# A change to a kernel

A Trainium2 kernel in raw Bass. Each change is traced through the code before it is run; then its result is given, and at the end why.

## The inputs

From the reference program:

~~~python
D_MODEL = 1024
BATCH = 1
SEQ = 256
DEPTH = 2
N_EVEN = (DEPTH + 1) // 2
N_ODD = DEPTH // 2
D_PLE = 256
D_FF = 2816
EPS = 1e-6
N_NORMS = 5
NEG_BIG = -1e30
F_MIN = 1e-6
LB_MAX = 0.999
A_HEADS = 8
A_HEAD_DIM = 64
A_WIDTH = A_HEADS * A_HEAD_DIM
A_CHUNK = 128
B_HEADS = 4
B_KEY_DIM = 128
B_VAL_DIM = 128
B_KW = B_HEADS * B_KEY_DIM
B_VW = B_HEADS * B_VAL_DIM
B_CHUNK = 64
EVEN_IN = 2 * A_WIDTH + 2 * B_KW + 2 * B_VW
EVEN_OUT = A_WIDTH + B_VW
C_HEADS = 8
C_NOPE = 128
C_ROPE = 64
C_V = 128
C_QK = C_NOPE + C_ROPE
Q_LORA = 384
KV_LORA = 256
ODD_IN = Q_LORA + KV_LORA + C_ROPE
ATTN_BLOCK = 128
ROPE_THETA = 10000.0
ATTN_SCALE = C_QK ** -0.5
DEPTH_2 = 1
ATTN_HEADS = 6
ATTN_HEAD_DIM = 64
ATTN_WIDTH = ATTN_HEADS * ATTN_HEAD_DIM
MOBA_BLOCK = 256
MOBA_TOPK = 3
MOBA_QUERY_CHUNK = 64
SSD_HEADS = 6
SSD_HEAD_DIM = 64
SSD_WIDTH = SSD_HEADS * SSD_HEAD_DIM
SSD_GROUPS = 2
SSD_STATE = 128
SSD_CONV = 4
SSD_CHUNK = 128
XBC_WIDTH = SSD_WIDTH + 2 * SSD_GROUPS * SSD_STATE
def setup_inputs(seed=0):
    out = dict(first_inputs(seed))
    for name, value in second_inputs(seed + 1).items():
        if name != "x":
            out[name + "_2"] = value
    return out
def setup_inputs(seed=0):
    import zlib
    import numpy as np
    out = dict(_drawn_inputs(seed))
    spreads = {}
    factors = {'gmlp_v_norm': 8.0,
     'gmlp_b_s': 8.0,
     'hgrn_out_norm': 8.0,
     'mla_q_a_norm': 8.0,
     'mla_kv_a_norm': 8.0,
     'mla_q_norm': 8.0,
     'mla_k_norm': 8.0,
     'conv_b_2': 7.12,
     'd_skip_2': 23.657,
     'ssd_norm_2': 15.111,
     'norm_ffn_2': 2.918,
     'norm_mix_2': 3.086,
     'dt_bias_2': 2.812,
     'a_log_2': 3.428,
     'pool_scale_2': 8.0}
    for name, (base, spread) in spreads.items():
        noise = np.random.default_rng([zlib.crc32(name.encode()), seed]).standard_normal(out[name].shape)
        drawn = base * np.exp(spread * noise) if base else spread * noise
        out[name] = __import__('jax').numpy.asarray(drawn.astype(out[name].dtype))
    for name, factor in factors.items():
        out[name] = (out[name] * factor).astype(out[name].dtype)
    return out
~~~

## The kernel

This version passes the check below. Parts that the changes do not touch are left out, as marked.

~~~python
import math
from contextlib import ExitStack
import concourse.bass as bass
from concourse import mybir
class Steps:
    def __init__(self, sem, names, calls=1):
        self.sem, self.names, self.calls, self.said = sem, names, calls, 0
    def after(self, name, call=0):
        return call * len(self.names) + self.names.index(name) + 1
    def done(self, instruction, name, call=0):
        self.said += 1
        assert self.said == self.after(name, call), (name, self.names[(self.said - 1) % len(self.names)])
        instruction.then_inc(self.sem, 1)
def build_block(nc, io, out):
    f32, f32r, i32 = mybir.dt.float32, mybir.dt.float32r, mybir.dt.int32
    ALU, ACT, AX = mybir.AluOpType, mybir.ActivationFunctionType, mybir.AxisListType
    P = 128
    T, D = io["x"].shape[1:]
    TT = T // P
    KT = D // P
    FF = io["ffn_w_gate"].shape[3]
    HC = 256
    NCH = FF // HC
    EPS = 1e-6
    assert T == 256 and D == 1024 and FF % HC == 0
    SLOT = 2048
    RING = 3
    FFN_SLOTS = 3 * NCH
# ... lines 29 to 31 left out
    for name in PLAN:
        base.append(total)
# ... lines 34 to 37 left out
    for name in PLAN:
        call_base.append([])
        bank_base.append([])
        for c, n in enumerate(FEATURES_OF[name]):
            call_base[-1].append(calls_so_far)
            bank_base[-1].append(banks_so_far)
# ... lines 44 to 48 left out
    with ExitStack() as stack:
        def sb(name, shape, dt=f32):
            return stack.enter_context(nc.sbuf_tensor(name, shape, dt))
        def sem(name):
            return stack.enter_context(nc.semaphore(name))
        SPARE = 10240
        SUM1, SUM2, SUM3, HIGH1, HIGH2, HIGH3 = (1536 + SLOT * i for i in range(6))
        MIX = 1536 + 6 * SLOT
# ... lines 57 to 62 stand in the diff
        x = sb("x_rows", [P, TT, D])
        xn = sb("xn", [P, TT, D])
# ... lines 65 to 68 left out
        prod_h = sb("prod_h", [P, 2, T], f32r)
        prod_l = sb("prod_l", [P, 2, T], f32r)
# ... lines 71 to 77 left out
        ones = sb("ones", [P, P])
        mean_sq = sb("mean_sq", [P, TT])
        rstd = sb("rstd", [P, TT])
        minus_half = sb("minus_half", [P, 16])
# ... lines 82 to 90 stand in the diff
        ssd_gain = sb("ssd_gain", [P, 384])
        pool_gain = sb("pool_gain", [P, 256])
# ... lines 93 to 102 left out
        arena = sb("arena", [P, 20552])
        ps = stack.enter_context(nc.psum_tensor("ps", [P, 8, 512], f32))
        def bank(b, w=512):
            return ps[:, b, 0:w]
# ... lines 107 to 112 left out
        weights_used = sem("weights_used")
# ... lines 114 to 120 left out
        cols_ready = sem("cols_ready")
# ... lines 122 to 127 left out
        turned = sem("turned")
# ... lines 129 to 134 left out
        prod_ready = sem("prod_ready")
        prod_turned = sem("prod_turned")
        blocks_ready = sem("blocks_ready")
        blocks_out = sem("blocks_out")
        blocks_moved = sem("blocks_moved")
        prod_high = sem("prod_high")
        prod_low = sem("prod_low")
# ... lines 142 to 144 left out
        sum_loaded = [sem(f"sum_loaded{j}") for j in range(2)]
        sum_ready, sum_high, sum_low = sem("sum_ready"), sem("sum_high"), sem("sum_low")
# ... lines 147 to 153 stand in the diff
            def __init__(self, s):
                self.sem, self.n = s, 0
# ... lines 156 to 159 left out
        act_link, dve_link, pool_link = Chain(act_chain), Chain(dve_chain), Chain(pool_chain)
# ... lines 161 to 171 left out
        for s, name in enumerate(PLAN):
# ... lines 173 to 176 left out
            if name == "hybrid":
                for j in range(2):
# ... lines 179 to 194 stand in the diff
        summed = [base[s] + PLACE["sum", g] for s, name in enumerate(PLAN) if name == "ffn" for g in PAIRS]
        spare = {base[s] + u: u for s in range(1, len(PLAN)) if PLAN[s - 1] == "ple" for u in range(2)}
# ... lines 197 to 202 left out
        def split_high(act, n):
# ... lines 204 to 209 left out
            if n in summed:
                act.wait_ge(last_sum_ready, summed.index(n) + 1)
# ... lines 212 to 217 left out
        def split_low(dve, n):
            if n < 2:
                for j, (ready, done) in enumerate(((first_high, first_low), (high_ready, split_ready))):
                    dve.wait_ge(ready, n + 1)
                    nc.vector.tensor_tensor(first_part(wl, n, j), first_part(raw, n, j), first_part(wh, n, j).bitcast(f32),
                                            ALU.subtract).then_inc(done, 1)
                return
            dve.wait_ge(high_ready, n + 1)
            nc.vector.tensor_tensor(low_of(n)[:, 0:width[n]], raw[:, n % RING, 0:width[n]],
                                    high_of(n)[:, 0:width[n]].bitcast(f32), ALU.subtract)\
              .then_inc(split_ready, 1)
        class Ahead:
            def __init__(self, split):
                self.split, self.n = split, 0
            def through(self, eng, n):
                while self.n <= min(n, total - 1):
                    self.split(eng, self.n)
                    self.n += 1
            def before(self, eng, n):
                self.through(eng, n + RING - 1)
        act_ahead, dve_ahead = Ahead(split_high), Ahead(split_low)
# ... lines 239 to 263 left out
        def project_out(pe, s, c, n, by_halves=True, rest=None, order=(0, 1, 2, 3)):
            for j in range(4):
# ... lines 266 to 270 left out
                for i, (kk, half, tt) in enumerate(pieces):
# ... lines 272 to 276 left out
                    if j == 1 and i == 3 and rest is not None:
                        rest()
                m.then_inc(weights_used, 1)
        def load_square(sp, n, w, order=(0, 1, 2, 3)):
            v = w.rearrange("(k p) n -> p k n", p=P)
            for s, b in enumerate(order):
# ... lines 283 to 289 left out
        def rows_product(pe, n, outs, first_of=None, halfway=None, after_k=None):
            for half in range(2):
                take_slot(pe, n + half)
                for kk in range(4):
                    if first_of is not None and kk % 2 == 0:
# ... lines 295 to 298 left out
                    if after_k is not None:
                        after_k(4 * half + kk)
                if half == 0 and halfway is not None:
                    halfway()
        def columns_product(pe, n, outs, w, first_of=None, halfway=None):
            for half in range(2):
                take_slot(pe, n + half)
                for kk in range(4):
                    if first_of is not None and kk % 2 == 0:
                        turned_by(pe, first_of, 0, 2 * half + kk // 2 + 1)
                    for j, o in enumerate(outs):
                        m = by_columns(o, 4 * half + kk, n + half, kk, w, j * P, half + kk == 0, half + kk == 4)
                m.then_inc(weights_used, 1)
                if half == 0 and halfway is not None:
# ... lines 313 to 403 left out
        def half_tile_dve(dve, s, tt, u, gain):
# ... lines 405 to 408 left out
            for k in range(4 * u, 4 * u + 4):
                m = nc.vector.scalar_tensor_tensor(out=htl[:, k, tt * P:(tt + 1) * P], in0=ps[:, 2 * tt + u, (k % 4) * P:(k % 4 + 1) * P],
                                                   scalar=cols[:, gain + k:gain + k + 1], in1=hth[:, k, tt * P:(tt + 1) * P].bitcast(f32),
                                                   op0=ALU.mult, op1=ALU.subtract)
            m.then_inc(cols_low, 1)
        def norm_act(act, s, gain, banks=(0, 1, 2, 3)):
# ... lines 415 to 420 left out
            elif PLAN[s] == "hybrid":
# ... lines 422 to 424 left out
            elif gain is not None:
# ... lines 426 to 452 left out
        def norm_dve(dve, s, gain, banks=(0, 1, 2, 3)):
# ... lines 454 to 459 left out
            elif PLAN[s] == "hybrid":
# ... lines 461 to 477 left out
        def rms_row_pe(pe, r, b):
            pe.wait_ge(r_steps, 3 * r + 1)
            for tt in range(TT):
                m = nc.tensor.matmul(ps[:, b, tt * P:(tt + 1) * P], ones[:, :], r_diag[:, tt, :], start=True, stop=True)
# ... lines 482 to 500 left out
        def ffn_load(sp, n, f, w_gate, w_up, w_down):
# ... lines 502 to 507 left out
            def down(slot, k0):
                v = raw_view(slot, 2, D)
                return [(v[:, j:j + 1, :], d[:, k0 + j:k0 + j + 1, :]) for j in range(2)]
            def load_far(sp, q, c):
                if q > 0:
                    sp.wait_ge(sums_used, 3 * q)
                for half, at in ((0, SUM1), (1, SUM3)):
                    v = arena[:, at:at + SLOT].rearrange("p (k n) -> p k n", k=4)
# ... lines 516 to 518 left out
            for i, (kind, c) in enumerate(ORDER):
                j = n + i
                if kind in ("a", "b"):
                    pieces = gate_up(raw_view(j, 4, 2 * HC), "ab".index(kind), c * HC)
                elif kind == "d":
                    pieces = down(j, 2 * c)
                elif kind == "b11":
                    pieces = gate_up(raw_view(j, 4, 2 * HC), 0, c * HC)
                elif kind == "b21":
                    pieces = gate_up(raw_view(j, 4, 2 * HC), 1, c * HC)
                elif kind == "b22":
# ... lines 530 to 534 left out
                elif kind != "sum":
                    if j == 2:
                        sp.wait_ge(raw_loaded[0], 32)
                    load_slot(sp, j, pieces)
                for q, g in enumerate(PAIRS):
# ... lines 540 to 546 stand in the diff
            return (1, 2) if c - 2 in PAIRS else (0, 1)
        def far(c):
            return c - 1 in PAIRS
        def mixed(j):
            return arena[:, MIX + 512 * j:MIX + 512 * (j + 1)].rearrange("p (k t) -> p k t", k=4)
        near_1, far_1 = (xn[:, t, 512:1024] for t in range(2))
        far_0 = arena[:, FAR_ROWS:FAR_ROWS + 2 * HC]
        diag = arena[:, R_DIAG:R_DIAG + TT * P].rearrange("p (t n) -> p t n", t=TT)
        def product_rows(c, tt):
            if far(c):
                return (far_0, far_1)[tt]
            if c in PAIRS:
                return (bank(0), near_1)[tt]
            return bank(gate_banks(c)[tt])
        def row_scale(c, tt):
            return 1.0 if far(c) or (c in PAIRS and tt == 1) else rstd[:, tt:tt + 1]
# ... lines 563 to 569 stand in the diff
            def gate_up(place, k, banks=(0, 1)):
                m = by_rows([bank(b) for b in banks], k, place, k % 4, 2 * HC, k == 0, k == KT - 1)
                if k % 4 == 3:
                    m.then_inc(weights_used, 1)
            def down(c, halfway=None):
                first, last, place = c == 0, c == NCH - 1, n + PLACE["d", c]
                h, l = (last_h, last_l) if last else product_home(c)
                pe.wait_ge(prod_low, f * NCH + TURN.index(c) + 1)
                take_slot(pe, place)
                pieces = [(kk, tt, half) for kk in range(2) for tt in range(TT) for half in range(2)]
                if last:
                    pieces.sort(key=lambda v: (v[1], v[2]) if s == FINAL else v[2])
                for i, (kk, tt, half) in enumerate(pieces):
                    at = kk * D + half * 512
                    m = product(bank(4 + 2 * tt + half), h[:, tt, kk * P:(kk + 1) * P], l[:, tt, kk * P:(kk + 1) * P],
                                wh[:, place % RING, at:at + 512], wl[:, place % RING, at:at + 512],
                                first and kk == 0, last and kk == 1)
                    if last and s == FINAL and i in (3, 5):
                        m.then_inc(final_ready, 1)
                    elif last and i == 3:
                        m.then_inc(half_ready, 1)
                    if halfway is not None and i == 3:
                        halfway()
                m.then_inc(weights_used, 1)
            def turn_product(b=2):
                for tt in range(TT):
                    for kk in range(2):
                        at = tt * HC + kk * P
                        m = nc.tensor.transpose(ps[:, b, at:at + P], prod[:, tt, kk * P:(kk + 1) * P], ident[:, :])
                m.then_inc(prod_turned, 1)
# ... lines 600 to 603 left out
            def first_by_features(pe):
# ... lines 605 to 626 left out
                for b in range(4):
# ... lines 628 to 631 left out
                    elif b in (0, 2) or s == 0:
# ... lines 633 to 639 left out
            def first_by_tiles(pe):
                for tt in range(TT):
# ... lines 642 to 653 left out
                            m.then_inc(weights_used, 1)
                    if tt == 0:
# ... lines 656 to 673 stand in the diff
                    w = slice(kk * 512, (kk + 1) * 512)
                    m = product(bank(b), rows_h(kk), rows_l(kk), w_h[:, w], w_l[:, w], first and kk == 0, last and kk == 3, not first)
# ... lines 676 to 682 left out
            def of_slot(kind, c):
                p = n + PLACE[kind, c]
                take_slot(pe, p)
                return wh[:, p % RING, :], wl[:, p % RING, :]
            def of_sum(high, low):
                return arena_r[:, high:high + SLOT], arena_r[:, low:low + SLOT]
# ... lines 689 to 694 stand in the diff
                pe.wait_ge(prod_ready, f * NCH + TURN.index(c - 1) + 1)
                quarter(0, *near[0], *of_slot("b11", c), True, True).then_inc(weights_used, 1)
# ... lines 697 to 699 left out
                quarter(0, *near[1], *of_slot("b21", c), False, True).then_inc(weights_used, 1)
                pe.wait_ge(sum_low, 3 * q + 3)
# ... lines 702 to 732 stand in the diff
                if s + 1 in ple_of:
# ... lines 734 to 745 stand in the diff
                for tt in tiles or product_tiles(c):
                    if far(c):
                        act.wait_ge(combined, 5 * pair_of(c - 1) + (4, 3)[tt])
                    elif c in PAIRS:
                        act.wait_ge(prod_ready, f * NCH + TURN.index(c))
                        if tt == 1:
                            act.wait_ge(combined, 5 * pair_of(c) + 5)
                    else:
                        act.wait_ge(weights_used, n + PLACE["b", c] + 1)
                    nc.scalar.activation(silu_g[:, tt, :], product_rows(c, tt)[:, 0:HC], ACT.Silu, scale=row_scale(c, tt)).then_inc(silu_ready, 1)
# ... lines 756 to 780 stand in the diff
                act.wait_ge(mix_ready, f + 1)
                nc.scalar.activation(arena_r[:, MIX_HIGH:MIX_HIGH + 4 * 512], arena[:, MIX:MIX + 4 * 512], ACT.Copy)
                v = arena_r[:, MIX_HIGH + 4 * 512:MIX_HIGH + 5 * 512].rearrange("p (k t) -> p k t", k=4)
                nc.scalar.activation(v, rows_turned[:, 4:KT, P:T], ACT.Copy).then_inc(mix_high, 1)
            def sum_high_of(c, j, high, at):
                act.wait_ge(sum_ready, 3 * pair_of(c) + j)
                nc.scalar.activation(arena_r[:, high:high + SLOT], arena[:, at:at + SLOT], ACT.Copy).then_inc(sum_high, 1)
            def evict(c, j):
                if j == 0:
                    act.wait_ge(weights_used, n + PLACE["b11", c] + 1)
# ... lines 791 to 794 left out
            def through(kind, c):
                act_ahead.through(act, n + PLACE[kind, c])
# ... lines 797 to 803 left out
            if s == 0:
                act.wait_ge(cols_turned, 2)
                nc.scalar.activation(cols[:, MIX2:ROWS_A], ps[:, 5, MIX2:ROWS_A], ACT.Copy).then_inc(cols_ready, 1)
                nc.scalar.activation(conv_cols[:, :], ps[:, 5, P:P + ROWS_B], ACT.Copy).then_inc(cols_ready, 1)
# ... lines 808 to 874 stand in the diff
            def multiply(c):
                for i, tt in enumerate(product_tiles(c)):
                    dve.wait_ge(silu_ready, TT * (f * NCH + TURN.index(c)) + i + 1)
                    m = nc.vector.scalar_tensor_tensor(out=prod[:, tt, :], in0=product_rows(c, tt)[:, HC:2 * HC], scalar=row_scale(c, tt),
                                                       in1=silu_g[:, tt, :], op0=ALU.mult, op1=ALU.mult)
# ... lines 880 to 893 stand in the diff
                                        high[:, :, :].bitcast(f32), ALU.subtract).then_inc(prod_low, 1)
            def pair_of(c):
                return len(PAIRS) * f + PAIRS.index(c)
            def row_diagonals():
                rms(dve, s)
                for tt in range(TT):
                    m = nc.vector.tensor_scalar(diag[:, tt, :], ident[:, :], rstd[:, tt:tt + 1], None, ALU.mult)
                m.then_inc(mix_diag, 1)
            def turned_rows():
                dve_link(dve, nc.vector.tensor_tensor(rows_turned, hth[:, :, :].bitcast(f32), htl[:, :, :].bitcast(f32), ALU.add))
# ... lines 904 to 910 stand in the diff
                dve_link(dve, nc.vector.tensor_tensor(mixed(1), mixed(0), a11, ALU.subtract))
                nc.vector.tensor_tensor(mixed(3), mixed(1), a12, ALU.add).then_inc(mix_ready, 1)
            def mix_low_parts():
                dve.wait_ge(mix_high, f + 1)
                nc.vector.tensor_tensor(arena_r[:, MIX:MIX + 4 * 512], arena[:, MIX:MIX + 4 * 512],
                                        arena_r[:, MIX_HIGH:MIX_HIGH + 4 * 512].bitcast(f32), ALU.subtract)
                at = MIX_HIGH + 4 * 512
                nc.vector.tensor_tensor(arena_r[:, MIX + 4 * 512:MIX + 5 * 512].rearrange("p (k t) -> p k t", k=4), rows_turned[:, 4:KT, P:T],
                                        arena_r[:, at:at + 512].bitcast(f32).rearrange("p (k t) -> p k t", k=4), ALU.subtract).then_inc(mix_low, 1)
            def raw_of(kind, c):
                p = n + PLACE[kind, c]
                dve.wait_ge(raw_loaded[p % RING], 32 * loads_through(p))
                return raw[:, p % RING, :]
            def sum_of(at):
                return arena[:, at:at + SLOT]
            def far_sum(c):
                q = pair_of(c)
                for loaded in sum_loaded:
                    dve.wait_ge(loaded, 32 * (q + 1))
                nc.vector.tensor_tensor(sum_of(SUM3), sum_of(SUM3), sum_of(SUM1), ALU.add).then_inc(sum_ready, 1)
            def near_sums(c):
                q = pair_of(c)
                w = raw_of("b11", c)
                dve.wait_ge(sum_ready, 3 * q + 1)
                dve.wait_ge(mix_low, f + 1)
                nc.vector.tensor_tensor(sum_of(SUM1), sum_of(SUM1), w, ALU.add).then_inc(sum_ready, 1)
                nc.vector.tensor_tensor(sum_of(SUM2), sum_of(SUM3), w, ALU.add).then_inc(sum_ready, 1)
            def last_sum(c):
                p = n + PLACE["sum", c]
                dve.wait_ge(split_ready, p - RING + 1)
                dve.wait_ge(sum_ready, 3 * pair_of(c) + 3)
                nc.vector.tensor_tensor(raw[:, p % RING, :], sum_of(SUM2), raw_of("b21", c), ALU.add).then_inc(last_sum_ready, 1)
            def sum_low_of(c, j, high, at):
                dve.wait_ge(sum_high, 3 * pair_of(c) + j)
                if j == 1:
                    dve.wait_ge(sum_ready, 3 * pair_of(c) + 3)
                if j == 3:
                    dve.wait_ge(last_sum_ready, pair_of(c) + 1)
                nc.vector.tensor_tensor(arena_r[:, at:at + SLOT], arena[:, at:at + SLOT], arena_r[:, high:high + SLOT].bitcast(f32),
                                        ALU.subtract).then_inc(sum_low, 1)
            def combine(c, j):
                q = 5 * pair_of(c)
                if j == 0:
                    dve.wait_ge(evicted, 2 * pair_of(c) + 2)
                    m = nc.vector.tensor_tensor(far_1, far_1, bank(3), ALU.subtract)
                elif j == 1:
                    dve.wait_ge(sums_used, 3 * pair_of(c) + 3)
                    m = nc.vector.tensor_tensor(near_1, near_1, bank(1), ALU.add)
                elif j == 2:
                    dve.wait_ge(combined, q + 2)
                    m = nc.vector.tensor_tensor(far_1, far_1, near_1, ALU.subtract)
                elif j == 3:
                    dve.wait_ge(weights_used, n + PLACE["b22", c] + 1)
                    m = nc.vector.tensor_tensor(far_0, bank(2), near_1, ALU.subtract)
                else:
                    dve.wait_ge(weights_used, n + PLACE["sum", c] + 1)
                    m = nc.vector.tensor_tensor(near_1, near_1, bank(3), ALU.add)
                m.then_inc(combined, 1)
            def through(kind, c):
                dve_ahead.through(dve, n + PLACE[kind, c])
# ... lines 971 to 976 left out
            if s == 0:
                dve.wait_ge(cols_ready, 3)
                nc.vector.tensor_tensor(lb[:, 0, :], cols[:, LB:LB + 4], cols[:, LB:LB + 4], ALU.subtract).then_inc(lb_steps, 1)
            multiply(0)
            row_diagonals()
            if s == 0:
                dve.wait_ge(lb_steps, 2)
                dve_link(dve, nc.vector.reciprocal(lb[:, 2, :], lb[:, 1, :]))
                dve_link(dve, nc.vector.tensor_tensor(lb[:, 2, :], lb[:, 2, :], lb[:, 1, :], ALU.mult))
# ... lines 986 to 1007 stand in the diff
                    combine(c, 2)
                    combine(c, 3)
                    multiply(c + 1)
# ... lines 1011 to 1053 stand in the diff
                turn_dve(dve, s + 1, 0, 2, dst=p_low, dst_h=p_high, banks=(3,))
            if s != FINAL:
                add_result(dve, s, 0.5 if f < 4 else 1.0)
        rows_turned = arena[:, SUM2:SUM2 + KT * T].rearrange("p (k t) -> p k t", k=KT)
# ... lines 1058 to 1060 left out
        last_h, last_l = hth[:, KT - 2:KT, :], htl[:, KT - 2:KT, :]
# ... lines 1062 to 1068 left out
        final_sq = arena[:, 1536:1536 + TT * D].rearrange("p (t n) -> p t n", t=TT)
        last_sq = arena[:, 4096:4097]
# ... lines 1071 to 1077 left out
        p_rows = arena[:, 0:TT * HC].rearrange("p (t n) -> p t n", t=TT)
        ple_sq = arena[:, 1536:1536 + TT * D].rearrange("p (t n) -> p t n", t=TT)
        gained = arena[:, 5120:5120 + TT * D].rearrange("p (t n) -> p t n", t=TT)
        ple_ms = arena[:, 4096:4096 + 2 * TT]
        ple_warm = arena[:, 4104:4105]
        ple_rs = arena[:, 4100:4100 + TT]
        gain_row = arena[:, 512:512 + D]
# ... lines 1085 to 1095 left out
        def ple_pe(pe, s, l):
# ... lines 1097 to 1101 left out
            for tt in range(TT):
                for kk in range(2):
                    for half in range(2):
                        c = kk * D + half * 512
                        m = product(bank(2 * tt + half), p_high[:, kk, tt * P:(tt + 1) * P], p_low[:, kk, tt * P:(tt + 1) * P],
# ... lines 1107 to 1123 left out
            for tt in range(TT):
                for j in (2, 3):
# ... lines 1126 to 1129 left out
                    for i, (kk, half) in enumerate(pieces):
# ... lines 1131 to 1145 left out
        def ple_act(act, s, l):
# ... lines 1147 to 1151 left out
            nc.scalar.activation(ple_warm, ones[:, 0:1], ACT.Sigmoid)
# ... lines 1153 to 1239 left out
        def repeated(v, axis, n):
            v = v.unsqueeze(axis)
            return v.broadcast_to([n if i == axis else d for i, d in enumerate(v.shape)])
# ... lines 1243 to 2435 left out
        def hybrid_act(act, s):
# ... lines 2437 to 2486 left out
            def row_high(j):
                act.wait_ge(HA_PE.sem, HA_PE.after(f"rows_turned{j}"))
# ... lines 2489 to 2529 left out
        def hybrid_dve(dve, s):
# ... lines 2531 to 2629 left out
            def low(k, n_k, src):
                return nc.vector.tensor_tensor(htl[:, k:k + n_k, :].rearrange("p k t -> p (k t)"), src,
                                               hth[:, k:k + n_k, :].bitcast(f32).rearrange("p k t -> p (k t)"), ALU.subtract)
# ... lines 2633 to 2712 left out
        def load_rows(q, which):
            for dst, at, v in which:
                q.dma_start(dst[at:at + v.shape[0], :], v).then_inc(gains_rows_loaded if v is PARAM_ROWS[0][2] else rows_loaded, 16)
# ... lines 2716 to 2742 left out
        def final_act(act):
            for tt, o, at, name in ((0, slice(0, D), mean_sq[:, 0:1], "0"), (1, slice(0, HD), mean_sq[:, 1:2], "1a"),
                                    (1, slice(HD, D), last_sq, "1b")):
                act.wait_ge(FIN_DVE.sem, FIN_DVE.after("sum" + name))
# ... lines 2747 to 2784 left out
        def _(pool):
# ... lines 2786 to 2792 left out
            nc.gpsimd.memset(ones[:, :], 1.0).then_inc(consts_ready, 1)
# ... lines 2794 to 2807 left out
        def _(act):
            load_rows(act, PARAM_ROWS)
            act.wait_ge(cols_turned, 1)
            nc.scalar.activation(cols[:, 0:MIX2], ps[:, 7, 0:MIX2], ACT.Copy).then_inc(cols_ready, 1)
            act.wait_ge(cols_ready, 1)
# ... lines 2813 to 2829 left out
        def _(dve):
            dve.wait_ge(cols_ready, 1)
# ... lines 2832 to 2883 left out
~~~

## The check

Each version is built for the chip and then run in the instruction-level simulator with its race detector on. The run must end, and the outputs must be finite and agree with the reference within bounds. A version can fail by a data race, a semaphore race, a deadlock, NaN or inf, wrong values, a read of memory that it has not written, or a refusal by the build. The simulator fills memory that was never written with NaN and refuses most reads of bytes that still belong to an earlier tile.

## Change 1, to the kernel above

~~~diff
--- before.py
+++ after.py
@@ -57,6 +57,7 @@
         MIX_HIGH = MIX + 5 * 4 * P
         FAR_ROWS = MIX_HIGH + 5 * 4 * P
         R_DIAG = FAR_ROWS + 2 * HC
+        MOVED = R_DIAG + TT * P
         raw = sb("raw", [P, RING, SLOT])
         wh = sb("wh", [P, RING, SLOT], f32r)
         wl = sb("wl", [P, RING, SLOT], f32r)
@@ -82,9 +83,8 @@
         p_high = sb("p_high", [P, 2, T], f32r)
         p_low = sb("p_low", [P, 2, T], f32r)
         prod_blocks = xn[:, 0, 0:512]
-        bounce = nc.dram_tensor("bounce", [P, 512], f32).ap()
+        bounce = [nc.dram_tensor(f"bounce{j}", [P, 512], f32).ap() for j in range(2)]
         prod_moved = xn[:, 1, 0:512]
-        moved_tiles = prod_moved.rearrange("p (q g t) -> p g q t", q=4, g=4)
         vnorm = sb("vnorm", [P, 512])
         onorm = sb("onorm", [P, 128])
         qk_norm = sb("qk_norm", [P, 2, 64])
@@ -147,7 +147,7 @@
         last_sum_ready = sem("last_sum_ready")
         sums_used = sem("sums_used")
         mix_diag, mix_row, mix_ready = sem("mix_diag"), sem("mix_row"), sem("mix_ready")
-        mix_high, mix_low = sem("mix_high"), sem("mix_low")
+        mix_taken, mix_high, mix_low = sem("mix_taken"), sem("mix_high"), sem("mix_low")
         evicted, combined = sem("evicted"), sem("combined")
         act_chain, dve_chain, pool_chain = sem("act_chain"), sem("dve_chain"), sem("pool_chain")
         class Chain:
@@ -179,16 +179,18 @@
                     width[base[s] + 2 + j] = 4 * 384
                     width[base[s] + 4 + j] = 4 * 262
         PAIRS = (5,)
-        ORDER = [("a", 0), ("b", 0), ("a", 1), ("b", 1), ("d", 0)]
-        waiting, c = [1], 2
-        while c < NCH - 1:
+        ORDER, waiting, c = [], [], 0
+        while c < NCH:
             if c in PAIRS:
                 ORDER += [("b11", c), ("b21", c), ("b22", c), ("d", waiting.pop(0)), ("sum", c)]
-                waiting, c = [c + 1, c], c + 2
+                waiting, c = waiting + [c + 1, c], c + 2
             else:
-                ORDER += [("a", c), ("b", c)] + [("d", w) for w in waiting]
-                waiting, c = [c], c + 1
-        ORDER += [("a", c), ("b", c)] + [("d", w) for w in waiting] + [("d", c)]
+                ORDER += [("a", c), ("b", c)]
+                if len(waiting) > 1:
+                    ORDER.append(("d", waiting.pop(0)))
+                waiting, c = waiting + [c], c + 1
+        LAST_DOWN = [ORDER[-1][1]] + waiting
+        ORDER += [("d", w) for w in waiting]
         assert len(ORDER) == FFN_SLOTS
         PLACE = {what: i for i, what in enumerate(ORDER)}
         TURN = [c for kind, c in ORDER if kind == "d"]
@@ -540,7 +542,9 @@
                     if i == PAIR_LOADS[g]:
                         sp.wait_ge(weights_used, n + 2)
                         load_far(sp, len(PAIRS) * f + q, g)
-        PAIR_LOADS = {g: (7 if q == 0 else PLACE["d", PAIRS[0]]) for q, g in enumerate(PAIRS)}
+        PAIR_LOADS = {g: max(6, PLACE["a", g - 1]) for g in PAIRS}
+        def early_low(c, k):
+            return TURN.index(c) - 2 > TURN.index(k) + 1
         def gate_banks(c):
             if c == 1:
                 return (2, 3)
@@ -563,7 +567,11 @@
         def product_tiles(c):
             return (1, 0) if far(c) else (0, 1)
         def product_home(c):
-            return (p_high, p_low) if far(c) else (prod_h, prod_l)
+            return (prod_h, prod_l) if TURN.index(c) % 2 else (p_high, p_low)
+        def moved_home(c):
+            return arena[:, MOVED:MOVED + 512] if TURN.index(c) % 2 else prod_moved
+        def moved_tiles(c):
+            return moved_home(c).rearrange("p (q g t) -> p g q t", q=4, g=4)
         def prod_tiles(v):
             return v[:, :, :].rearrange("p t (k q m) -> p (t k) q m", k=2, q=4)
         def ffn_pe(pe, n, s, f):
@@ -656,18 +664,20 @@
                         turn_tile(pe, s, 1, 0)
                         turn_tile(pe, s, 1, 1)
             def plain(c, between=None):
+                if c - 2 in PAIRS:
+                    pe.wait_ge(combined, 5 * (len(PAIRS) * f + PAIRS.index(c - 2)) + 4)
+                elif c > 1:
+                    pe.wait_ge(prod_ready, f * NCH + TURN.index(0 if c == 2 else c - 1) + 1)
                 for half, kind in enumerate("ab"):
                     take_slot(pe, n + PLACE[kind, c])
                     for kk in range(4):
                         gate_up(n + PLACE[kind, c], 4 * half + kk, gate_banks(c))
                     if half == 0 and between is not None:
                         between()
-            def turn_first():
-                pe.wait_ge(prod_ready, f * NCH + 1)
-                turn_product(0)
+            def spread_rstd():
                 pe.wait_ge(mix_diag, f + 1)
                 for tt in range(TT):
-                    m = nc.tensor.matmul(ps[:, 1, tt * P:(tt + 1) * P], ones[:, :], diag[:, tt, :], start=True, stop=True)
+                    m = nc.tensor.matmul(ps[:, 7, tt * P:(tt + 1) * P], ones[:, :], diag[:, tt, :], start=True, stop=True)
                 m.then_inc(mix_row, 1)
             def quarter(b, rows_h, rows_l, w_h, w_l, first, last):
                 for kk in range(4):
@@ -689,6 +699,7 @@
             def pair(c):
                 q = len(PAIRS) * f + PAIRS.index(c)
                 near = [of_tile(v, 0, 0) for v in (hth, htl)], [of_tile(v, 0, 1) for v in (hth, htl)]
+                pe.wait_ge(prod_ready, f * NCH + TURN.index(c - 1))
                 pe.wait_ge(mix_low, f + 1)
                 pe.wait_ge(sum_low, 3 * q + 1)
                 quarter(3, *of_mix(2), *of_sum(HIGH3, SUM3), True, True).then_inc(sums_used, 1)
@@ -702,31 +713,27 @@
                 quarter(1, *of_mix(1), *of_sum(HIGH2, SUM2), True, True).then_inc(sums_used, 1)
                 pe.wait_ge(evicted, 2 * q + 2)
                 quarter(2, *of_mix(3), *of_slot("b22", c), False, True).then_inc(weights_used, 1)
-                down(c - 1)
+                down(ORDER[PLACE["b22", c] + 1][1])
                 pe.wait_ge(combined, 5 * q + 1)
                 quarter(3, *of_mix(4), *of_slot("sum", c), False, True).then_inc(weights_used, 1)
-                pe.wait_ge(combined, 5 * q + 4)
             if after_ple(s):
                 first_by_tiles(pe)
             else:
                 first_by_features(pe)
-            plain(1, turn_first)
-            if s == 0:
-                pe.wait_ge(cols_ready, 3)
-            down(0)
-            pe.wait_ge(prod_ready, f * NCH + 2)
-            pe.wait_ge(mix_ready, f + 1)
-            waiting, c = [1], 2
+            plain(1, spread_rstd)
+            c = 2
             while c < NCH - 1:
                 if c in PAIRS:
                     pair(c)
-                    waiting, c = [c + 1, c], c + 2
+                    c += 2
                 else:
                     plain(c)
-                    for w in waiting:
-                        down(w)
-                    pe.wait_ge(prod_ready, f * NCH + TURN.index(c) + 1)
-                    waiting, c = [c], c + 1
+                    if c == 2:
+                        pe.wait_ge(mix_taken, f + 1)
+                        if s == 0:
+                            pe.wait_ge(cols_ready, 3)
+                    down(ORDER[PLACE["b", c] + 1][1])
+                    c += 1
             def turn_last():
                 pe.wait_ge(prod_ready, (f + 1) * NCH)
                 turn_product()
@@ -734,12 +741,10 @@
                     pe.wait_ge(p_loaded, 16 * (ple_of[s + 1] + 1))
                     turn_bank(0, 2, p_rows, 3)
             plain(NCH - 1)
-            if len(waiting) == 1:
-                down(waiting[0], turn_last)
-            else:
-                down(waiting[0])
-                turn_last()
-                down(waiting[1])
+            for w in LAST_DOWN[:-2]:
+                down(w)
+            turn_last()
+            down(LAST_DOWN[-2])
             down(NCH - 1)
         def ffn_act(act, n, s, f):
             def silu(c, tiles=None):
@@ -756,25 +761,25 @@
             def pair_of(c):
                 return len(PAIRS) * f + PAIRS.index(c)
             def moves(c):
-                return f * (NCH - 2) + TURN.index(c)
+                return f * (NCH - 1) + TURN.index(c) + 1
             def move_out(c):
                 act.wait_ge(blocks_ready, moves(c))
-                act.dma_start(bounce, prod_blocks).then_inc(blocks_out, 16)
+                act.dma_start(bounce[TURN.index(c) % 2], prod_blocks).then_inc(blocks_out, 16)
             def move_in(c):
                 act.wait_ge(blocks_out, 16 * moves(c))
                 if TURN.index(c) > 1:
-                    act.wait_ge(prod_low, f * NCH + TURN.index(c))
-                act.dma_start(prod_moved.rearrange("p (q c) -> p q c", q=4),
-                              bounce.rearrange("(q n) (r c) -> (n r) q c", q=4, r=4)).then_inc(blocks_moved, 16)
+                    act.wait_ge(prod_low, f * NCH + TURN.index(c) - 1)
+                act.dma_start(moved_home(c).rearrange("p (q c) -> p q c", q=4),
+                              bounce[TURN.index(c) % 2].rearrange("(q n) (r c) -> (n r) q c", q=4, r=4)).then_inc(blocks_moved, 16)
             def moved(c):
                 act.wait_ge(blocks_moved, 16 * moves(c))
             def high(c):
                 moved(c)
-                if not far(c) and PLACE["d", c] > 4:
-                    act.wait_ge(weights_used, n + max(PLACE["d", w] for w in TURN[:TURN.index(c)] if not far(w)) + 1)
-                nc.scalar.activation(prod_tiles(product_home(c)[0]), moved_tiles, ACT.Copy).then_inc(prod_high, 1)
+                if TURN.index(c) > 1:
+                    act.wait_ge(weights_used, n + PLACE["d", TURN[TURN.index(c) - 2]] + 1)
+                nc.scalar.activation(prod_tiles(product_home(c)[0]), moved_tiles(c), ACT.Copy).then_inc(prod_high, 1)
             def high_turned(i, b, to):
-                act.wait_ge(prod_turned, 2 * f + i)
+                act.wait_ge(prod_turned, f + i)
                 nc.scalar.activation(to[:, :, :], bank(b).rearrange("p (t k) -> p t k", t=TT), ACT.Copy)\
                   .then_inc(prod_high, 1)
             def mix_high_parts():
@@ -808,67 +813,67 @@
                 act.wait_ge(lb_steps, 1)
                 nc.scalar.activation(lb[:, 1, :], lb[:, 0, :], ACT.Exp).then_inc(lb_steps, 1)
             rms(act, s)
+            def next_of(c):
+                return TURN[TURN.index(c) + 1]
             silu(0)
-            through("d", 0)
-            high_turned(1, 0, prod_h)
+            act_ahead.through(act, n + 4)
+            move_out(0)
             act_ahead.through(act, n + 5)
+            move_in(0)
             silu(1)
+            high(0)
             act_ahead.through(act, n + 6)
             move_out(1)
+            move_in(1)
             mix_high_parts()
-            move_in(1)
-            act_ahead.through(act, n + 7)
-            high(1)
-            late, c = None, 2
+            c = 2
             while c < NCH - 1:
                 if c in PAIRS:
+                    k = ORDER[PLACE["b22", c] + 1][1]
                     evict(c, 0)
-                    high(c - 1)
-                    through("d", c - 1)
+                    high(next_of(k))
+                    through("d", k)
                     evict(c, 1)
                     through("sum", c)
                     silu(c + 1)
                     act_ahead.through(act, n + PLACE["sum", c] + 1)
                     move_out(c + 1)
-                    silu(c, (0,))
+                    silu(c)
                     move_in(c + 1)
                     act_ahead.through(act, n + PLACE["sum", c] + 2)
-                    silu(c, (1,))
+                    move_out(c)
                     act_ahead.through(act, n + PLACE["sum", c] + 3)
-                    high(c + 1)
-                    move_out(c)
-                    act_ahead.through(act, n + PLACE["sum", c] + 4)
+                    if early_low(c, k):
+                        high(TURN[TURN.index(c) - 2])
                     move_in(c)
-                    late, c = c, c + 2
+                    c += 2
                     continue
-                pair_next = c + 1 in PAIRS
-                if pair_next:
+                k = ORDER[PLACE["b", c] + 1][1]
+                if c + 1 in PAIRS:
                     sum_high_of(c + 1, 1, HIGH3, SUM3)
-                    through("b11", c + 1)
+                act_ahead.through(act, n + PLACE["a", c] + 3)
+                high(next_of(k))
+                silu(c)
+                if c + 1 in PAIRS:
                     sum_high_of(c + 1, 2, HIGH1, SUM1)
+                act_ahead.through(act, n + PLACE["b", c] + 3)
+                if c + 1 in PAIRS:
                     sum_high_of(c + 1, 3, HIGH2, SUM2)
-                elif late is None:
-                    through("a", c + 1)
-                silu(c)
-                if late is not None:
-                    high(late)
-                    through("a", c + 1)
-                    late = None
-                through(*(("b21", c + 1) if pair_next else ("b", c + 1)))
                 move_out(c)
-                if pair_next:
-                    through("b22", c + 1)
+                act_ahead.through(act, n + PLACE["d", k] + 3)
                 move_in(c)
-                if not pair_next:
-                    through("d", c)
-                    high(c)
                 c += 1
+            act_ahead.through(act, n + PLACE["a", c] + 3)
+            if len(LAST_DOWN) < 5:
+                high(LAST_DOWN[1])
             silu(c)
-            if late is not None:
-                high(late)
+            for k, after in zip(LAST_DOWN, LAST_DOWN[2:-1]):
+                act_ahead.through(act, n + PLACE["d", k] + 2)
+                high(after)
             act_ahead.through(act, n + FFN_SLOTS)
-            high_turned(2, 2, last_h)
+            high_turned(1, 2, last_h)
             if s + 1 in ple_of:
+                act.wait_ge(prod_low, f * NCH + NCH - 2)
                 turn_act(act, s + 1, 0, 2, dst=p_high, banks=(3,))
             act_ahead.before(act, n + FFN_SLOTS - 1)
         def ffn_dve(dve, n, s, f):
@@ -880,14 +885,14 @@
                 m.then_inc(prod_ready, 1)
             def turn_blocks(c):
                 dve.wait_ge(prod_ready, f * NCH + TURN.index(c) + 1)
-                if TURN.index(c) > 1:
-                    dve.wait_ge(blocks_out, 16 * (f * (NCH - 2) + TURN.index(c) - 1))
+                if TURN.index(c) > 0:
+                    dve.wait_ge(blocks_out, 16 * (f * (NCH - 1) + TURN.index(c)))
                 nc.vector.transpose(prod_blocks.rearrange("p (r g t) -> p g r t", r=4, g=4),
                                     prod[:, :, :].rearrange("p t (k n r) -> p (t k) r n", k=2, r=4)).then_inc(blocks_ready, 1)
             def low(c):
                 h, l = product_home(c)
                 dve.wait_ge(prod_high, f * NCH + TURN.index(c) + 1)
-                nc.vector.tensor_tensor(prod_tiles(l), moved_tiles, prod_tiles(h).bitcast(f32), ALU.subtract).then_inc(prod_low, 1)
+                nc.vector.tensor_tensor(prod_tiles(l), moved_tiles(c), prod_tiles(h).bitcast(f32), ALU.subtract).then_inc(prod_low, 1)
             def low_turned(c, b, to, high):
                 dve.wait_ge(prod_high, c + (f * NCH + 1))
                 nc.vector.tensor_tensor(to[:, :, :], bank(b).rearrange("p (t k) -> p t k", t=TT),
@@ -904,7 +909,10 @@
             def mix_rows():
                 v = rows_turned
                 dve.wait_ge(mix_row, f + 1)
-                dve_link(dve, nc.vector.tensor_tensor(v, v, repeated(bank(1, T), 1, KT), ALU.mult))
+                nc.vector.tensor_tensor(v, v, repeated(bank(7, T), 1, KT), ALU.mult).then_inc(mix_taken, 1)
+            def mix():
+                v = rows_turned
+                dve.wait_ge(mix_taken, f + 1)
                 a11, a12, a21, a22 = (v[:, 4 * half:4 * half + 4, tt * P:(tt + 1) * P] for tt in range(TT) for half in range(2))
                 nc.vector.tensor_tensor(mixed(2), a11, a21, ALU.subtract)
                 dve_link(dve, nc.vector.tensor_tensor(mixed(0), a21, a22, ALU.subtract))
@@ -986,22 +994,25 @@
                 dve_link(dve, nc.vector.tensor_tensor(lb[:, 0, :], lb[:, 2, :], lb[:, 2, :], ALU.subtract))
                 dve_link(dve, nc.vector.tensor_scalar(lb[:, 0, :], lb[:, 0, :], 0.0, 0.999, ALU.max, ALU.min))
                 dve_link(dve, nc.vector.tensor_scalar(lb[:, 1, :], lb[:, 0, :], -1.0, 1.0, ALU.mult, ALU.add))
+            def next_of(c):
+                return TURN[TURN.index(c) + 1]
+            turn_blocks(0)
             dve_ahead.through(dve, n + 4)
             turned_rows()
-            low_turned(0, 0, prod_l, prod_h)
+            mix_rows()
             dve_ahead.through(dve, n + 5)
-            mix_rows()
+            mix()
             multiply(1)
             turn_blocks(1)
-            far_sum(PAIRS[0])
+            low(0)
             dve_ahead.through(dve, n + 6)
             mix_low_parts()
-            dve_ahead.through(dve, n + 7)
-            low(1)
-            late, c = None, 2
+            c = 2
             while c < NCH - 1:
                 if c in PAIRS:
-                    through("d", c - 1)
+                    k = ORDER[PLACE["b22", c] + 1][1]
+                    low(next_of(k))
+                    through("d", k)
                     combine(c, 0)
                     through("sum", c)
                     combine(c, 1)
@@ -1011,43 +1022,39 @@
                     turn_blocks(c + 1)
                     dve_ahead.through(dve, n + PLACE["sum", c] + 1)
                     combine(c, 4)
-                    dve_ahead.through(dve, n + PLACE["sum", c] + 2)
                     multiply(c)
                     turn_blocks(c)
-                    low(c + 1)
-                    dve_ahead.through(dve, n + PLACE["sum", c] + 4)
-                    late, c = c, c + 2
+                    dve_ahead.through(dve, n + PLACE["sum", c] + 3)
+                    if early_low(c, k):
+                        low(TURN[TURN.index(c) - 2])
+                    c += 2
                     continue
-                pair_next = c + 1 in PAIRS
-                if pair_next:
-                    if c + 1 != PAIRS[0]:
-                        far_sum(c + 1)
+                k = ORDER[PLACE["b", c] + 1][1]
+                if c + 1 in PAIRS:
+                    far_sum(c + 1)
                     near_sums(c + 1)
-                    sum_low_of(c + 1, 1, HIGH3, SUM3)
-                    through("b11", c + 1)
-                elif late is None:
-                    through("a", c + 1)
+                else:
+                    dve_ahead.through(dve, n + PLACE["a", c] + 3)
+                low(next_of(k))
                 multiply(c)
                 turn_blocks(c)
-                if late is not None:
-                    low(late)
-                    through("a", c + 1)
-                    late = None
-                if pair_next:
+                if c + 1 in PAIRS:
+                    sum_low_of(c + 1, 1, HIGH3, SUM3)
+                    dve_ahead.through(dve, n + PLACE["a", c] + 3)
                     sum_low_of(c + 1, 2, HIGH1, SUM1)
-                    through("b21", c + 1)
+                dve_ahead.through(dve, n + PLACE["b", c] + 3)
+                if c + 1 in PAIRS:
                     last_sum(c + 1)
                     sum_low_of(c + 1, 3, HIGH2, SUM2)
-                    through("b22", c + 1)
-                    low(c)
-                else:
-                    through("b", c + 1)
-                    through("d", c)
-                    low(c)
+                dve_ahead.through(dve, n + PLACE["d", k] + 3)
                 c += 1
+            dve_ahead.through(dve, n + PLACE["a", c] + 3)
+            if len(LAST_DOWN) < 5:
+                low(LAST_DOWN[1])
             multiply(NCH - 1)
-            if late is not None:
-                low(late)
+            for k, after in zip(LAST_DOWN, LAST_DOWN[2:-1]):
+                dve_ahead.through(dve, n + PLACE["d", k] + 2)
+                low(after)
             dve_ahead.through(dve, n + FFN_SLOTS)
             low_turned(NCH - 1, 2, last_l, last_h)
             if s + 1 in ple_of:
~~~

### Trace

1. Hunks in order.
 - MOVED: 512 new arena columns after R_DIAG.
 - `bounce` becomes two DRAM tensors; `moved_tiles` becomes a function.
 - `mix_taken`: new semaphore.
 - ORDER, LAST_DOWN, TURN: down products lag by two chunks.
 - PAIR_LOADS moves; `early_low` is added.
 - `product_home` and `moved_home` alternate by turn parity.
 - PE: `plain` gains waits, `spread_rstd` uses bank 7, and `pair`, the main loop and the tail change.
 - ACT: `moves`, `move_out`, `move_in`, `high` and the schedule change.
 - DVE: `turn_blocks`, `low`, `mix_rows`/`mix` and the schedule change.

2. ORDER by hand, NCH = 2816/256 = 11. Slots are a0 0, b0 1, a1 2, b1 3, a2 4, b2 5, d0 6, a3 7, b3 8, d1 9, a4 10, b4 11, d2 12, b11 13, b21 14, b22 15, d3 16, sum 17, a7 18, b7 19, d4 20, a8 21, b8 22, d6 23, a9 24, b9 25, d5 26, a10 27, b10 28, d7 29, d8 30, d9 31, d10 32. That is 33 = FFN_SLOTS. TURN = 0,1,2,3,4,6,5,7,8,9,10 and LAST_DOWN = [7,8,9,10]. The PE loop takes slots in exactly this order.

3. Arena space. SUM1 is 1536, MIX 13824, MIX_HIGH 16384, FAR_ROWS 18944, R_DIAG 19456, MOVED 19712, and MOVED ends at 20224, below 20552. Whether another stage prefetches into that tail lies in omitted lines.

4. PSUM banks. `plain(2)` rewrites banks 0 and 1 after prod_ready 1, which `multiply(0)` gives. `plain(3)` waits for 3 and `plain(4)` for 4. `plain(7)` uses banks 1 and 2 after `combined` 5q+4, which covers combine 1 and combine 3. `plain(8)` waits for prod_ready 8, so the bank 0 reads of chunk 5 are over. Bank 7 is written by `spread_rstd` and read by `mix_rows`; the first `down(0)` write follows `pe.wait_ge(mix_taken, f + 1)`. These rewrites are ordered.

5. Does silu_g lose its guard, since `plain(2)` waits only for multiply 0? ACT runs `move_out(1)` before `silu(2)`, and its blocks_ready wait follows `multiply(1)`. Likewise `silu(1)` follows `move_out(0)`, and `silu(5)` follows `move_out(6)`. Later chunks follow from the PE waits.

6. Deadlock, start. PE slot 6 needs prod_low 1. DVE `low(0)` needs `high(0)`, issued after `silu(1)` (slot 3). `mix_rows` needs mix_row, issued by PE between slots 2 and 3 once mix_diag is there. ACT through slot 9 needs slot 6 consumed, which is available. At c=4, `near_sums` reads raw slot 13, whose load needs slot 10 split; DVE split through 12 in the previous trip. No cycle there.

7. Deadlock, pair and tail. DVE `low(4)` needs `high(4)`, after `evict(5,0)`, which needs slot 13. Slot 13 needs sum_low 1 and prod_ready 5, both already issued. Slot 16 needs prod_low 4, given at c=4. ACT through 20 needs slot 17, which needs combine 0. In the tail, `high(9)` waits for slot 29, whose down needs prod_low 8, given at c=9. The counts meet.

8. Product homes. `high(c)` waits for the down product two turns back, the last reader of the same home. At the end ACT writes p_high for the ple stage: PE issues `turn_bank` after `down(8)`, and `prod_low` f*11+9 covers `low(8)`. That order holds.

9. Double-buffered bounce. `move_out` of turn t overwrites the tensor that `move_in` of turn t-2 read. `high` of turn t-2 has already waited for that move: before turn 2, `high(0)`; before turn 5 (chunk 6), `high(3)`; before turn 6 (chunk 5), `high(4)`; before turn 7, `high(6)`. Every one is covered. blocks_out also holds: each `move_out` has its `move_in` wait before the next `move_out` is issued.

10. Is blocks_moved as tidy? `moved(c)` waits for `16 * moves(c)` on one semaphore, fed by every `move_in`. For f=0, first trips: `move_in(0)`, `high(0)` waits for 16, `move_in(1)`, `high(1)` waits for 32, `move_in(2)`. At c=3 `high(2)` waits for 48 before `move_in(3)`; at c=4 `high(3)` waits for 64 before `move_in(4)`. One transfer is in flight at a time.

11. The pair trip, c=5, k=3. ACT waits for 80 in `high(4)`, then runs `move_out(6)`, `silu(5)`, `move_in(6)` (target 96), `through` 19, `move_out(5)`, `through` 20. Then `if early_low(c, k)`: TURN.index(5)-2 = 4 against TURN.index(3)+1 = 4, and 4 > 4 is false, so no `high` runs. `move_in(5)` (target 112) is issued at once. The removed lines had `high(c + 1)` before `move_in(c)`, so its wait for chunk 6's move is gone from this interval.

12. Does something else order the two moves? `move_in(5)` waits for blocks_out 112 and `prod_low` 5. The former is the two outbound copies; the latter is `low(4)`. `turn_blocks(5)` waits for blocks_out of chunk 6, not blocks_moved. The slot waits up to 20 need PE slot 17, which needs combine results and no product of chunk 6. Nothing printed waits on `blocks_moved` for `move_in(6)` to land before `move_in(5)` is issued.

13. Consequence. At c=7 ACT runs `high(next_of(4))` = `high(6)`, waiting for blocks_moved 96. As the Trainium skill's page on DMA states, each participating engine posts its own +1, DMAs on one issuing queue do not complete in FIFO order, and two in flight on one semaphore let a wait pass before the earlier has fully landed. So, if both moves are in flight, 96 can be met partly by chunk 5's increments, and `high(6)` would read MOVED too early.

14. It recurs. After `high(6)`, `move_in(7)` waits for blocks_out and prod_low 6, while chunk 5's move has no `blocks_moved` wait until `high(5)` at c=8. The separate bounce and moved buffers remove the address conflict, but not the shared counter.

15. Weighing. Counts, banks, slots and homes close, with no deadlock found. The open doubt is the blocks_moved wait in the first FFN, at target 96: if the two DMAs are unordered, the increments of both can meet it. It follows from program order rather than rare timing, so the race detector should report a semaphore race. Stale-data effects would come only behind it. The alternative is a pass, should the detector treat the two ACT-queue moves as ordered.

Verdict before the run: it fails with a semaphore race (chance of passing: 16 in 100).

### Result

The version passed the check.

## Why change 1 passed

A near version failed with a data race:

~~~text
RaceCondition: Single-core race (core 0)
WRITE(p_high) without proper synchronization with prior op READ(p_high) which is DVE instruction #319, but this WRITE is only synchronized with DVE instructions through #317.
Prior Instruction I-3533 : DVE TensorTensor wait:S[prod_high]>=21 out=[dt.float32r@p_low_set:[[512, 128], [1, 512]]] in=[dt.float32@arena_set+19712:[[20552, 128], [32, 4], [128, 4], [1, 32]], dt.float32@p_high_set:[[512, 128], [1, 512]]] op=AluOpType.subtract  update:S[prod_low]++1
[cut]
~~~

From that version to this one:

~~~diff
--- before.py
+++ after.py
@@ -568,5 +568,5 @@
             return (1, 0) if far(c) else (0, 1)
         def product_home(c):
-            return (p_high, p_low) if TURN.index(c) % 2 else (prod_h, prod_l)
+            return (prod_h, prod_l) if TURN.index(c) % 2 else (p_high, p_low)
         def moved_home(c):
             return arena[:, MOVED:MOVED + 512] if TURN.index(c) % 2 else prod_moved
@@ -853,10 +853,11 @@
                     sum_high_of(c + 1, 1, HIGH3, SUM3)
                 act_ahead.through(act, n + PLACE["a", c] + 3)
+                high(next_of(k))
+                silu(c)
                 if c + 1 in PAIRS:
                     sum_high_of(c + 1, 2, HIGH1, SUM1)
+                act_ahead.through(act, n + PLACE["b", c] + 3)
+                if c + 1 in PAIRS:
                     sum_high_of(c + 1, 3, HIGH2, SUM2)
-                high(next_of(k))
-                silu(c)
-                act_ahead.through(act, n + PLACE["b", c] + 3)
                 move_out(c)
                 act_ahead.through(act, n + PLACE["d", k] + 3)
~~~

The tightest place is the end of an FFN whose next stage is in `ple_of` (`if s + 1 in ple_of:`), where `turn_act(act, s + 1, 0, 2, dst=p_high, banks=(3,))` takes p_high for the next stage. The guard is `act.wait_ge(prod_low, f * NCH + NCH - 2)`. For f=1 it waits for 20, which is `low` of turn 8 (chunk 8). Turn 9 (chunk 9) signals 21.

So the guard holds only if turn 9 does not use p_high. `return (prod_h, prod_l) if TURN.index(c) % 2 else (p_high, p_low)` ensures this: turn 8 is p_high's last user, turn 9 uses prod_h, and turn 10 uses last_h. PE's own reads in `down(8)` precede `turn_last()`, because `LAST_DOWN[:-2]` is chunks 7 and 8.

The near version had the parity reversed. Its message names a DVE subtract waiting on `prod_high` 21, reading arena offset 19712 (MOVED, odd turns) and p_high: `low(9)` at f=1. The p_high write is synchronized only through DVE #317, not #319. The message does not name the write. The printed writes to p_high after that read are `turn_act` and the next FFN's `high(1)`, and `high(1)` is ordered behind a later DVE `turn_blocks(1)`, past #319, so `turn_act` is the one that fits. The reordered `sum_high_of` calls are not tied to this message. The rule, from the message, is that a write must be ordered after the prior read.

The trace in hindsight. Step 15 went wrong as a forecast. Step 15 says "the race detector should report a semaphore race". That left out that `move_in(5)` first waits for `blocks_out` 112, the full count of `move_out(5)`, which ACT issued behind `move_in(6)` on the same queue. No printed line states the detector's rule.

`early_low(5, 3)` compares `4 > 4`, so `move_in(5)` is issued with no `blocks_moved` wait for `move_in(6)` before it, and `high(6)` waits for 96. By the skill page, an engine's increment lands only after its earlier writes, so the wait for `blocks_out` 112 means that chunk 6 has fully landed.

Step 14 stops short: the waits for chunk 7 (128, after `move_in(8)`) and chunk 8 (144, after `move_in(9)`) come after the next move in the same way. Step 9's cover for turns 7, 8 and 9 rests on such waits too (96, 112 and 128). Step 8 reached the right guard but did not say that it depends on turn parity.

To carry over. When two buffers alternate by turn and a later stage reuses one, compute which turn last uses it and compare that turn's count with the literal in the reuse wait. Before taking two DMAs on one semaphore to be in flight together, look for a wait between them on another DMA issued behind the first on the same queue and engines.
